# A change to a kernel

A Trainium2 kernel in raw Bass for eight cores. Each change is traced through the code before it is run; then its result is given, and at the end why.

## The inputs

From the reference program:

~~~python
D_MODEL = 1024
BATCH = 1
SEQ = 2048
DEPTH = 1
CHUNK = 64
CONV_WIDTH = 3
D_CONV = D_MODEL
CONV_GROUPS = 16
HEAD_DIM = 64
N_Q_HEADS = 16
N_KV_HEADS = 2
GQA_GROUP = N_Q_HEADS // N_KV_HEADS
D_ATTN = N_Q_HEADS * HEAD_DIM
D_KV = N_KV_HEADS * HEAD_DIM
WINDOW = 128
WINDOW_CHUNKS = WINDOW // CHUNK
RMS_EPS = 1e-6
NEG_INF = -1e30
SPLIT_SIZES = (D_CONV, D_CONV, D_CONV, D_CONV,
               D_ATTN, D_KV, D_KV, D_ATTN,
               D_MODEL, D_MODEL)
SPLIT_POINTS = tuple(int(v) for v in np.cumsum(SPLIT_SIZES)[:-1])
D_IN_PROJ = int(sum(SPLIT_SIZES))
kernel_name = "hybrid_shortconv_swa_sink_gated_merge"
_drawn_inputs = setup_inputs
def setup_inputs(seed: int = 0) -> dict:
    key = jax.random.key(seed)
    ks = jax.random.split(key, 10)
    x = jax.random.normal(ks[0], (BATCH, SEQ, D_MODEL), jnp.float32)
    norm_pre = 1.0 + 0.05 * jax.random.normal(ks[1], (DEPTH, D_MODEL), jnp.float32)
    w_in = jax.random.normal(ks[2], (DEPTH, D_MODEL, D_IN_PROJ), jnp.float32) * D_MODEL ** -0.5
    conv_w = jax.random.normal(ks[3], (DEPTH, CONV_WIDTH, D_CONV), jnp.float32) * CONV_WIDTH ** -0.5
    sinks = 0.5 * jax.random.normal(ks[4], (DEPTH, N_Q_HEADS), jnp.float32)
    w_proj_a = jax.random.normal(ks[5], (DEPTH, D_CONV, D_MODEL), jnp.float32) * D_CONV ** -0.5
    w_proj_b = jax.random.normal(ks[6], (DEPTH, D_ATTN, D_MODEL), jnp.float32) * D_ATTN ** -0.5
    w_out = jax.random.normal(ks[7], (DEPTH, D_MODEL, D_MODEL), jnp.float32) * D_MODEL ** -0.5
    norm_post = 1.0 + 0.05 * jax.random.normal(ks[8], (DEPTH, D_MODEL), jnp.float32)
    return {"x": x, "norm_pre": norm_pre, "w_in": w_in, "conv_w": conv_w, "sinks": sinks,
            "w_proj_a": w_proj_a, "w_proj_b": w_proj_b, "w_out": w_out, "norm_post": norm_post}
def setup_inputs(seed=0):
    import zlib
    import numpy as np
    out = dict(_drawn_inputs(seed))
    spreads = {}
    factors = {'sinks': 8.0}
    for name, (base, spread) in spreads.items():
        noise = np.random.default_rng([zlib.crc32(name.encode()), seed]).standard_normal(out[name].shape)
        drawn = base * np.exp(spread * noise) if base else spread * noise
        out[name] = __import__('jax').numpy.asarray(drawn.astype(out[name].dtype))
    for name, factor in factors.items():
        out[name] = (out[name] * factor).astype(out[name].dtype)
    return out
~~~

## The kernel

This version passes the check below. Parts that the changes do not touch are left out, as marked.

~~~python
from contextlib import ExitStack
import numpy as np
import concourse.bass as bass
from concourse import mybir
CORES = 8
P = 128
D = 1024
KT = D // P
SEQ = 2048
T = SEQ // CORES
NT = T // P
CHUNK = 64
NC = T // CHUNK
HALO = CHUNK
TH = HALO + T
HD = 64
NH = 16
GROUPS = 2
PAIRS = NH // 2
CW = 3
TC = T + CW - 1
SCALE = HD ** -0.5
EPS = 1e-6
NEG = -1e30
WIDE = 512
NWIDE = D // WIDE
PIECE = 1024
RAW, RING = 5, 8
HALVED = 3
X_PARTS = [(0, 1), (1, 2)] + [(k, k + 2) for k in range(2, KT, 2)]
ROWS_BEFORE = 5
WARM = 10
CHANNEL_MAJOR = ("q", "zb", "xa", "c", "za", "b")
CHUNKS = (
# ... lines 35 to 40 left out
TOKEN_MAJOR = ("ga", "pa", "gb", "pb")
JOBS, FIRST_JOB, PIECES = [], [], []
for chunk, (kind, at) in enumerate(CHUNKS):
# ... lines 44 to 48 left out
    elif kind in TOKEN_MAJOR:
        JOBS += [(kind, (at, t), first, t) for t in range(NT)]
        PIECES += [chunk] * 4
    else:
        JOBS += [(kind, at * 4 + n, first, n) for n in range(4)]
        PIECES += [chunk] * 4
FIRST_JOB.append(len(JOBS))
JOB = {(kind, tile): j for j, (kind, tile, _, _) in enumerate(JOBS)}
OUT_PIECE = len(PIECES)
PIECES += [len(CHUNKS)] * 4 + [len(CHUNKS) + 1] * 4
NPIECES = len(PIECES)
BLOCKS = [(HALO + t * P, HALO + (t + 1) * P) for t in range(NT)] + [(0, HALO)]
JOB_BANKS = 4
SCORE_BANK, TURN_BANK, VALUE_BANK = 4, 5, 6
EARLY_BANKS = (0, 1, 2, 3, VALUE_BANK, VALUE_BANK + 1)
EARLY = len(EARLY_BANKS)
JOB_BANK = [EARLY_BANKS[j] if j < EARLY else (j - EARLY) % JOB_BANKS for j in range(len(JOBS))]
DRAINED_WITH = [j + (kind in CHANNEL_MAJOR and n % 2 == 0) for j, (kind, _, _, n) in enumerate(JOBS)]
RELEASE = [(JOB_BANK[last], sum(DRAINED_WITH[i] == i and JOB_BANK[i] == JOB_BANK[last] for i in range(last + 1)))
           for last in DRAINED_WITH]
SIDE_BY_SIDE = {jobs[0]: jobs for jobs in (range(0, FIRST_JOB[1]), range(FIRST_JOB[1], EARLY), range(EARLY, EARLY + 2))}
NORM_JOB = 2
DRAINED_BESIDE = {0: [], 1: [], NORM_JOB: [0, 1], NORM_JOB + 1: [2, 3]}
DRAINED_BESIDE.update((j, [j]) for j in range(NORM_JOB + 2, len(JOBS)))
SPLIT_BESIDE = {**DRAINED_BESIDE, NORM_JOB: [], NORM_JOB + 1: [3, 1], 5: [], 11: [11, 5]}
NORM_AFTER = 5
TURN_V_AFTER = EARLY
PAIR_STEPS = [tuple(j + n for n in (0, 1, 2, 3, 4, 6, 7)) for j in (10, 19, 28, 35)] + [
    tuple(JOB["q", 4] + n for n in steps) for steps in
    ((2, 3, 4, 5, 6, 7, 8), (5, 6, 7, 8, 8, 9, 10), (8, 9, 10, 11, 11, 12, 13), (10, 11, 12, 13, 13, 14, 15))]
TURNS_BEFORE_SCORES = [sum(other[5] <= step[0] for other in PAIR_STEPS) for step in PAIR_STEPS]
SCORES_BEFORE_TURN = [sum(other[0] < step[5] for other in PAIR_STEPS) for step in PAIR_STEPS]
VALUE_STEPS = [tuple(PAIR_STEPS[s][-1] + n for n in (2, 4, 5)) for s in (1, 3)] + [
    (PAIR_STEPS[5][-1] + 1, PAIR_STEPS[5][-1] + 2, PAIR_STEPS[5][-1] + 3),
    (PAIR_STEPS[7][-1], PAIR_STEPS[7][-1] + 1, PAIR_STEPS[7][-1] + 2)]
SCORES_AFTER, MAX_AT, EXP_AT, SUM_AT, PROBS_AT, TURN_AFTER, TURNED_AT = (
    {j: s for s, j in enumerate(step)} for step in zip(*PAIR_STEPS))
VALUES_AFTER, ATTENDED_AT, UB_AT = ({j: i for i, j in enumerate(step)} for step in zip(*VALUE_STEPS))
GATES = [(kind, tile) for kind, tile, _, n in JOBS if kind in ("za", "zb") and n % 2 == 1]
FIRST_COUNTS = {1: (3, 1), 2: (1, 3, 0, 0)}
HI_COUNTS = {4: (1, 2, 1, 0), 2: (2, 2)}
LO_COUNTS = {4: (0, 2, 1, 1), 2: (1, 3)}
def splits(counts, ahead):
    beside = {j: [] for j in range(-1, len(JOBS))}
    for chunk in range(1, len(CHUNKS) + 1):
        pieces = [p for p in range(NPIECES) if PIECES[p] == chunk]
        jobs = range(FIRST_JOB[chunk - 1], FIRST_JOB[chunk])
        for j, n in zip(jobs, FIRST_COUNTS.get(chunk, counts[len(jobs)])):
            beside[j - ahead * (chunk in FIRST_COUNTS)] += pieces[:n]
            pieces = pieces[n:]
    return beside
HI_BESIDE = splits(HI_COUNTS, 1)
LO_BESIDE = splits(LO_COUNTS, 0)
def build_program():
    nc = bass.Bass("TRN2", target_bir_lowering=False)
    f32, f32r = mybir.dt.float32, mybir.dt.float32r
    ACT, ALU, AX = mybir.ActivationFunctionType, mybir.AluOpType, mybir.AxisListType
    def dram(name, shape, kind="ExternalInput"):
        return nc.dram_tensor(name, shape, f32, kind=kind).ap()
# ... lines 108 to 115 left out
    def sb(name, shape, dt=f32):
        return ctx.enter_context(nc.sbuf_tensor(name, shape, dt))
    def sem(name):
        return ctx.enter_context(nc.semaphore(name))
# ... lines 120 to 125 left out
    queries = sb("queries", [P, 4, NC, P], f32r)
    keys = sb("keys", [P, GROUPS, 2, TH], f32r)
    v_hi, v_lo = sb("v_hi", [P, NC, P], f32r), sb("v_lo", [P, NC, P], f32r)
    probs = sb("probs", [P, 2, NC, P])
# ... lines 130 to 160 left out
    bank = ctx.enter_context(nc.psum_tensor("bank", [P, 8, WIDE], f32))
# ... lines 162 to 173 left out
    bank_free = [sem(f"bank_free{n}") for n in range(8)]
    khi_ready, klo_ready, vT_done, vhi_ready, vlo_ready = map(
        sem, ("khi_ready", "klo_ready", "vT_done", "vhi_ready", "vlo_ready"))
    qhi_ready, tanh_ready, gate_ready = map(sem, ("qhi_ready", "tanh_ready", "gate_ready"))
    tap2_done, tap1_done, conv_done, gated_ready, tanh_normed = map(
        sem, ("tap2_done", "tap1_done", "conv_done", "gated_ready", "tanh_normed"))
    uahi_ready, ualo_ready = sem("uahi_ready"), sem("ualo_ready")
    scores_done, low_copied, scores_added, masked, max_ready, top_ready, negm_ready, exp_done = map(
        sem, ("scores_done", "low_copied", "scores_added", "masked", "max_ready", "top_ready", "negm_ready", "exp_done"))
    den_ready, rden_ready, probs_ready, pT_done, pthi_ready, ptlo_ready = map(
        sem, ("den_ready", "rden_ready", "probs_ready", "pT_done", "pthi_ready", "ptlo_ready"))
    values_done, attended, ubhi_ready, ublo_ready = map(sem, ("values_done", "attended", "ubhi_ready", "ublo_ready"))
    msum_ready, mT_done, mhi_ready, mlo_ready = map(sem, ("msum_ready", "mT_done", "mhi_ready", "mlo_ready"))
    rows_done, osq_done, oms_added, ors_ready, y_ready, res_added = map(
        sem, ("rows_done", "osq_done", "oms_added", "ors_ready", "y_ready", "res_added"))
    stored = sem("stored")
    def out_bank(t, begin, end):
        if (t, begin, end) == OUT_PARTS[-1]:
            return bank[:, SCORE_BANK, 0:end - begin]
        c = begin // WIDE
        return bank[:, OUT_BANK[t][c], begin - c * WIDE:end - c * WIDE]
    def f(ap):
        return ap.bitcast(f32)
    halves = (slice(0, PIECE // 2), slice(PIECE // 2, PIECE))
    def job_bank(j):
        return bank[:, JOB_BANK[j], :]
    def pair_banks(j, n):
        return bank[:, JOB_BANK[j] - 1:JOB_BANK[j] + 1, 0:n]
    def drained(j):
        return bank_free[RELEASE[j][0]], RELEASE[j][1]
    def frees(j):
        return bank_free[RELEASE[j][0]]
    def twice(ap):
        return ap.unsqueeze(1).to_broadcast([P, 2, ap.shape[1]])
    def piece_tile(ring, first, k, columns, wide=WIDE):
        per = PIECE // wide
        at = k % per * wide
        return ring[:, (first + k // per) % RING, at + columns.start:at + columns.stop]
    OUT_PARTS = [(0, 0, WIDE), (0, WIDE, D), (1, 0, WIDE), (1, WIDE, WIDE + WIDE // 2), (1, WIDE + WIDE // 2, D)]
    STORED_PARTS = [(t, begin, begin + WIDE) for t in range(NT) for begin in range(0, D, WIDE)]
    OUT_BANK = ((VALUE_BANK, VALUE_BANK + 1), (JOB_BANK[-4], JOB_BANK[-3]))
    values_bank = bank[:, VALUE_BANK:VALUE_BANK + 2, :].rearrange("p b (c g n) -> p (b c) g n", g=GROUPS, n=P)
    scores_banks = bank[:, SCORE_BANK:TURN_BANK + 1, :].rearrange("p b (c r n) -> p (b c) r n", r=2, n=P)
    ctx.enter_context(nc.allow_non_contiguous_dma(reason="small constants, once"))
    with ctx, nc.Block() as block:
        @block.sync
        def _(sp):
            def load_half(p, h):
                sp.dma_start(w_raw[:, p, halves[h]], pieces[p][:, halves[h]]).then_inc(half_loaded[2 * p + h], 16)
            def load(p):
                if p >= RAW:
                    sp.wait_ge(wlo_ready, p - RAW + 1)
                sp.dma_start(w_raw[:, p % RAW, :], pieces[p]).then_inc(raw_loaded[p % RAW], 16)
            for n, (begin, end) in enumerate(X_PARTS):
                tiles = slice(begin % 2, begin % 2 + end - begin)
                sp.dma_start(xt[:, begin:end, :], x_turned[begin // 2][:, tiles, :]).then_inc(x_loaded[n], 16)
                if begin % 2 == 0:
                    load_half(begin // 4, begin // 2 % 2)
# ... lines 232 to 239 left out
            for p in range(ROWS_BEFORE, NPIECES):
                load(p)
                if p == 2 * RING:
                    sp.dma_start(gpost[:, :], norm_post.to_broadcast([P, D])).then_inc(gpost_loaded, 16)
            for n, (t, begin, end) in enumerate(STORED_PARTS):
                sp.wait_ge(res_added, n + 1)
                sp.dma_start(out[t][:, begin:end], x_rows[:, t, begin:end]).then_inc(stored, 16)
            sp.wait_ge(stored, 16 * len(STORED_PARTS))
        @block.tensor
        def _(pe):
            def three(dst, stationary, moving, first, last):
                (s_hi, s_lo), (v_hi_, v_lo_) = stationary, moving
                for n, (s, v) in enumerate(((s_hi, v_hi_), (s_hi, v_lo_), (s_lo, v_hi_))):
                    mm = nc.tensor.matmul(dst, s, v, start=first and n == 0, stop=last and n == 2)
                return mm
            def channel_tile(j, k, tokens, wide=WIDE):
# ... lines 256 to 258 left out
                if n == 0 and k % per == 0:
                    pe.wait_ge(half_lo_ready if p < HALVED else wlo_ready, p + 1)
                if n == 0 and p < HALVED and k % per == per // 2:
                    pe.wait_ge(wlo_ready, p + 1)
                if j == 0:
                    pe.wait_ge(hlo_ready, k + 1)
                cols = slice(n * P, (n + 1) * P)
                return three(job_bank(j)[:, 0:tokens.stop - tokens.start],
                             [piece_tile(w, first, k, cols, wide) for w in (w_hi, w_lo)],
                             [h[:, k, tokens] for h in (h_hi, h_lo)], k == 0, k == KT - 1)
            def channel_job(j, tokens):
                for k in range(KT):
                    mm = channel_tile(j, k, tokens)
                mm.then_inc(job_done, 1)
            def channel_jobs(jobs, tokens, wide=WIDE):
                for k in range(KT):
                    for j in jobs:
                        mm = channel_tile(j, k, tokens, wide)
                        if k == KT - 1:
                            mm.then_inc(job_done, 1)
                    if NORM_JOB in jobs and k == NORM_AFTER:
                        norm_spread()
            def token_job(j, first, t, halves, at):
                for k in range(KT):
                    if t == 0 and k % 2 == 0:
                        pe.wait_ge(wlo_ready, first + k // 2 + 1)
                    mm = three(job_bank(j), [u[:, k, at + t * P:at + (t + 1) * P] for u in halves],
                               [piece_tile(w, first, k, slice(0, WIDE)) for w in (w_hi, w_lo)], k == 0, k == KT - 1)
                mm.then_inc(job_done, 1)
            def values_turned():
                pe.wait_ge(*drained(JOB["v", 0]))
                for c in range(NC):
                    mm = nc.tensor.transpose(bank[:, TURN_BANK, c * P:(c + 1) * P],
                                             v_turned[:, c * CHUNK:(c + 2) * CHUNK], ident[:, :])
                mm.then_inc(vT_done, 1)
            def scores(s):
                pe.wait_ge(*drained(JOB["q", s]))
                pe.wait_ge(klo_ready, 1)
                if s:
                    pe.wait_ge(scores_added, s)
                else:
                    pe.wait_ge(rstd2_ready, 1)
                    pe.wait_ge(vlo_ready, 1)
                if TURNS_BEFORE_SCORES[s]:
                    pe.wait_ge(ptlo_ready, TURNS_BEFORE_SCORES[s])
                for c in range(NC):
                    mm = nc.tensor.matmul(scores_banks[:, c, :, :], queries[:, s % 4, c, :],
                                          keys[:, s % GROUPS, :, c * CHUNK:(c + 2) * CHUNK], start=True, stop=True)
                mm.then_inc(scores_done, 1)
            def probs_turned(s):
                pe.wait_ge(probs_ready, s + 1)
                if s:
                    pe.wait_ge(ptlo_ready, s)
                pe.wait_ge(scores_added, SCORES_BEFORE_TURN[s])
                for c in range(NC):
                    mm = nc.tensor.transpose(bank[:, TURN_BANK, c * P:(c + 1) * P], probs[:, s % 2, c, :], ident[:, :])
                mm.then_inc(pT_done, 1)
            def values(i):
                pe.wait_ge(ptlo_ready, 2 * i + 2)
                if i:
                    pe.wait_ge(attended, i)
                else:
                    for j in range(JOB_BANKS, EARLY):
                        pe.wait_ge(*drained(j))
                for c in range(NC):
                    mm = three(values_bank[:, c, :, :], [v[:, c, :] for v in (v_hi, v_lo)],
                               [pt[:, :, c, :] for pt in (pt_hi, pt_lo)], True, True)
                mm.then_inc(values_done, 1)
            def merged_turned(c, t):
                n = c * NT + t
                pe.wait_ge(msum_ready, n + 1)
                if n >= 2:
                    pe.wait_ge(mlo_ready, n - 1)
                for k in range(4):
                    at = c * WIDE + k * P
                    mm = nc.tensor.transpose(bank[:, SCORE_BANK + n % 2, k * P:(k + 1) * P],
                                             merged[:, t, at:at + P], ident[:, :])
                mm.then_inc(mT_done, 1)
            def norm_spread():
                pe.wait_ge(xrs_ready, 1)
                for n, (begin, end) in enumerate(BLOCKS):
                    mm = nc.tensor.matmul(bank[:, SCORE_BANK, begin:end], x_rstd[:, n:n + 1].to_broadcast([P, P]),
                                          ident[:, 0:end - begin], start=True, stop=True)
                pe.wait_ge(twin_ready, 1)
                for n in range(2):
                    mm = nc.tensor.matmul(bank[:, SCORE_BANK, TH + n:TH + NC:2], twin[:, n, :], x_rstd[:, 0:NT],
                                          start=True, stop=True)
                mm.then_inc(rstd_spread, 1)
            pe.wait_ge(ident_ready, 1)
            for _ in range(WARM):
                nc.tensor.matmul(bank[:, TURN_BANK, 0:P], ident[:, :], ident[:, :], start=True, stop=True)
            for j, (kind, tile, first, n) in enumerate(JOBS):
                for i in SIDE_BY_SIDE.get(j, [j]):
                    if JOB_BANK[i] in JOB_BANK[:i]:
                        pe.wait_ge(*drained(max(o for o in range(i) if JOB_BANK[o] == JOB_BANK[i])))
                if j in SIDE_BY_SIDE:
                    if kind == "v":
                        channel_jobs(SIDE_BY_SIDE[j], slice(0, TH), 2 * P)
                    else:
                        channel_jobs(SIDE_BY_SIDE[j], slice(HALO, TH))
                elif j < EARLY + 2:
                    pass
                elif kind in ("xa", "c"):
# ... lines 362 to 366 left out
                elif kind == "pa":
                    pe.wait_ge(ualo_ready, KT // 2)
                    token_job(j, first, n, (ua_hi, ua_lo), 0)
                else:
                    pe.wait_ge(ublo_ready, PAIRS // 2)
                    token_job(j, first, n, (ub_hi, ub_lo), 0)
                if j == TURN_V_AFTER:
# ... lines 374 to 382 left out
                if (kind, tile) == ("gb", (1, 0)):
                    merged_turned(0, 1)
            def out_part(t, begin, end, half):
                c = begin // WIDE
                for k in range(half * 4, half * 4 + 4):
                    p = OUT_PIECE + half * 4 + c * 2 + k % 4 // 2
                    pe.wait_ge(wlo_ready, p + 1)
                    pe.wait_ge(mlo_ready, half * NT + t + 1)
                    at = k % 2 * WIDE - c * WIDE
                    cols = slice(at + begin, at + end)
                    mm = three(out_bank(t, begin, end), [m[:, k, t * P:(t + 1) * P] for m in (m_hi, m_lo)],
                               [w[:, p % RING, cols] for w in (w_hi, w_lo)], k == 0, k == KT - 1)
                return mm
            pe.wait_ge(attended, PAIRS // 2)
            for j in (len(JOBS) - 4, len(JOBS) - 3):
                pe.wait_ge(*drained(j))
            for t, begin, end in OUT_PARTS:
                if end - begin == WIDE:
                    out_part(t, begin, end, 0)
                if (t, begin) == (0, 0):
                    merged_turned(1, 1)
            for t, begin, end in OUT_PARTS:
                if end - begin < WIDE:
                    out_part(t, begin, end, 0)
                out_part(t, begin, end, 1).then_inc(rows_done, 1)
        @block.scalar
        def _(act):
            A = nc.scalar
            def split_half_hi(p, h):
                act.wait_ge(half_loaded[2 * p + h], 16)
                A.activation(w_hi[:, p, halves[h]], w_raw[:, p, halves[h]], ACT.Copy).then_inc((half_hi_ready, whi_ready)[h], 1)
            def split_hi(p):
                if p < HALVED:
                    split_half_hi(p, 0)
                    split_half_hi(p, 1)
                    return
                act.wait_ge(raw_loaded[p % RAW], 16 * (p // RAW + (p % RAW >= HALVED)))
                if p >= RING:
                    act.wait_ge(job_done, FIRST_JOB[PIECES[p - RING] + 1])
                A.activation(w_hi[:, p % RING, :], w_raw[:, p % RAW, :], ACT.Copy).then_inc(whi_ready, 1)
            def copy_low(s):
                act.wait_ge(scores_done, s + 1)
                if s >= 2:
                    act.wait_ge(pT_done, s - 1)
                A.activation(probs[:, s % 2, :, :], scores_banks[:, :, 1, :], ACT.Copy).then_inc(low_copied, 1)
            def exponentials(s):
                act.wait_ge(negm_ready, s + 1)
                for c in range(NC):
                    A.activation(probs[:, s % 2, c, :], probs[:, s % 2, c, :], ACT.Exp, bias=negm[:, c:c + 1],
                                 scale=q_scale[:, c:c + 1], accum_out=esum[:, c:c + 1])
                A.activation(esink[:, :], negm[:, :], ACT.Exp, bias=sink[:, s:s + 1]).then_inc(exp_done, 1)
            def probabilities(s):
                act.wait_ge(rden_ready, s + 1)
                for c in range(NC):
                    i_ = A.activation(probs[:, s % 2, c, :], probs[:, s % 2, c, :], ACT.Copy, scale=rden[:, c:c + 1])
                i_.then_inc(probs_ready, 1)
            def probs_hi(s):
                act.wait_ge(pT_done, s + 1)
                if s >= 2:
                    act.wait_ge(values_done, s // 2)
                A.activation(pt_hi[:, s % 2, :, :].rearrange("p c n -> p (c n)"), bank[:, TURN_BANK, :],
                             ACT.Copy).then_inc(pthi_ready, 1)
            def ub_high(i):
                act.wait_ge(attended, i + 1)
                A.activation(ub_hi[:, 2 * i:2 * i + 2, :], gate_b[:, 2 * i:2 * i + 2, :], ACT.Copy,
                             scale=0.5).then_inc(ubhi_ready, 1)
            def merged_hi(c, t):
                n = c * NT + t
                act.wait_ge(mT_done, n + 1)
                A.activation(m_hi[:, c * 4:c * 4 + 4, t * P:(t + 1) * P],
                             bank[:, SCORE_BANK + n % 2, :].rearrange("p (k n) -> p k n", n=P), ACT.Copy,
                             scale=0.5).then_inc(mhi_ready, 1)
            def x_norm():
                for n, rows in enumerate([x_rows[:, t, :] for t in range(NT)] + [halo_rows]):
                    act.wait_ge(rows_loaded[n], 16)
                    squared = y[:, n, :] if n < NT else halo_rows
                    i_ = A.activation(squared, rows, ACT.Square, scale=D ** -0.5,
                                      accum_out=x_sq[0:rows.shape[0], n:n + 1])
                i_.then_inc(xsq_done, 1)
            def norm_forms():
                A.activation(q_scale[:, :], bank[:, SCORE_BANK, TH:TH + NC], ACT.Copy, scale=SCALE)
                A.activation(q_nscale[:, :], bank[:, SCORE_BANK, TH:TH + NC], ACT.Copy, scale=-SCALE)
                A.activation(half_rstd[:, :], x_rstd[:, :], ACT.Copy, scale=0.5)
                A.activation(rstd2[:, :], bank[:, SCORE_BANK, 0:TH], ACT.Square).then_inc(rstd2_ready, 1)
            def act_part(j, kind, tile):
                if DRAINED_WITH[j] != j:
                    return
                if kind == "k":
                    act.wait_ge(*drained(j))
                    for g in range(GROUPS):
                        for half in range(2):
                            i_ = A.activation(keys[half * HD:(half + 1) * HD, g, 0, :], k_normed[g * HD:(g + 1) * HD, :],
                                              ACT.Copy)
                    i_.then_inc(khi_ready, 1)
                elif kind == "q":
# ... lines 478 to 481 left out
                    for a in range(2):
                        r = slice(a * HD, (a + 1) * HD)
                        A.activation(queries[r, tile % 4 - 1:tile % 4 + 1, :, a * CHUNK:(a + 1) * CHUNK], q[r],
                                     ACT.Copy).then_inc(qhi_ready, 1)
                elif kind in ("zb", "za"):
                    act.wait_ge(*drained(j))
                    n = GATES.index((kind, tile))
                    if n > 0:
                        act.wait_ge(gate_ready, n)
                    A.activation(gates[:, 0:2, :], gates[:, 2:4, :], ACT.Tanh, scale=0.5).then_inc(tanh_ready, 1)
                elif kind in ("ga", "gb"):
# ... lines 493 to 497 left out
                    else:
                        before, at = {("ga", 1): ("pa", 0), ("gb", 0): ("pa", 1), ("gb", 1): ("pb", 0)}[kind, c]
                        act.wait_ge(*drained(JOB[before, (at, t)]))
                    A.activation(tanh_wide[:, t, :], job_bank(j), ACT.Tanh, scale=half_rstd[:, t:t + 1]).then_inc(frees(j), 1)
                    if kind == "ga":
                        act.wait_ge(*drained(j))
                        A.activation(tanh_wide[:, t, :], tanh_wide[:, t, :], ACT.Copy,
                                     scale=x_rstd[:, t:t + 1]).then_inc(tanh_normed, 1)
            act.dma_start(consts[:, :], small).then_inc(consts_loaded, 16)
            act.wait_ge(consts_loaded, 16)
            for k in range(KT):
                act.wait_ge(x_loaded[max(n for n, (begin, _) in enumerate(X_PARTS) if begin <= k)], 16)
                A.activation(h_hi[:, k, :], xt[:, k, :], ACT.Copy, scale=gpre[:, k:k + 1]).then_inc(hhi_ready, 1)
                if k % 2 == 0:
                    split_half_hi(k // 4, k // 2 % 2)
# ... lines 513 to 515 left out
            for j, (kind, tile, first, n) in enumerate(JOBS):
# ... lines 517 to 526 left out
                if j == TURN_V_AFTER + 1:
                    act.wait_ge(vT_done, 1)
                    A.activation(v_hi[:, :, :].rearrange("p c n -> p (c n)"), bank[:, TURN_BANK, :],
                                 ACT.Copy).then_inc(vhi_ready, 1)
                before, at_before = JOBS[j - 1][0:2]
                if before == "c" and at_before % 2 == 1:
                    act.wait_ge(*drained(j - 1))
                    if at_before >= 4:
                        act.wait_ge(ualo_ready, (at_before - 4) // 2 + 1)
# ... lines 536 to 538 left out
                if before == "b" and at_before % 2 == 1:
                    act.wait_ge(*drained(j - 1))
                    A.activation(ua_hi[:, at_before - 1:at_before + 1, :], conv[:, at_before % 4 - 1:at_before % 4 + 1, :],
                                 ACT.Copy, scale=0.5).then_inc(uahi_ready, 1)
                if kind == "pb" and tile == (1, 0):
                    merged_hi(0, 1)
                if kind == "gb" and tile == (1, 0):
                    merged_hi(0, 0)
                if j == NORM_JOB:
                    act.wait_ge(rstd_spread, 1)
                    A.activation(rstd[:, :], bank[:, SCORE_BANK, 0:TH], ACT.Copy).then_inc(rstd_ready, 1)
                for p in HI_BESIDE[j]:
                    split_hi(p)
# ... lines 552 to 561 left out
            merged_hi(1, 1)
            for n, (t, begin, end) in enumerate(OUT_PARTS):
                act.wait_ge(rows_done, n + 1)
                A.activation(merged[:, t, begin:end], out_bank(t, begin, end), ACT.Square, scale=D ** -0.5,
                             accum_out=out_sq[:, n:n + 1]).then_inc(osq_done, 1)
        @block.vector
        def _(dve):
            V = nc.vector
            def split_half_lo(p, h):
                dve.wait_ge((half_hi_ready, whi_ready)[h], p + 1)
                V.tensor_tensor(w_lo[:, p, halves[h]], w_raw[:, p, halves[h]], f(w_hi[:, p, halves[h]]),
                                ALU.subtract).then_inc((half_lo_ready, wlo_ready)[h], 1)
            def split_lo(p):
                if p < HALVED:
                    split_half_lo(p, 0)
                    split_half_lo(p, 1)
                    return
                dve.wait_ge(whi_ready, p + 1)
                V.tensor_tensor(w_lo[:, p % RING, :], w_raw[:, p % RAW, :], f(w_hi[:, p % RING, :]),
                                ALU.subtract).then_inc(wlo_ready, 1)
            def maxima(s, step):
                if step == 0:
                    dve.wait_ge(low_copied, s + 1)
                    V.tensor_tensor(probs[:, s % 2, :, :], scores_banks[:, :, 0, :], probs[:, s % 2, :, :],
                                    ALU.add).then_inc(scores_added, 1)
                elif step == 1:
                    dve.wait_ge(scores_added, s + 1)
                    V.tensor_scalar(probs[:, s % 2, 0, 0:CHUNK], probs[:, s % 2, 0, 0:CHUNK], halo_mask, None,
                                    ALU.add).then_inc(masked, 1)
                    dve.wait_ge(masked, s + 1)
                    V.tensor_reduce(mx[:, :], probs[:, s % 2, :, :], AX.X, ALU.max).then_inc(max_ready, 1)
                elif step == 2:
                    dve.wait_ge(max_ready, s + 1)
                    V.tensor_tensor(top[:, :], mx[:, :], q_nscale[:, :], ALU.mult).then_inc(top_ready, 1)
                else:
                    dve.wait_ge(top_ready, s + 1)
                    V.tensor_scalar(negm[:, :], top[:, :], nsink[:, s:s + 1], None, ALU.min).then_inc(negm_ready, 1)
            def sums(s, step):
                if step == 0:
                    dve.wait_ge(exp_done, s + 1)
                    V.tensor_tensor(den[:, :], esum[:, :], esink[:, :], ALU.add).then_inc(den_ready, 1)
                else:
                    dve.wait_ge(den_ready, s + 1)
                    V.reciprocal(rden[:, :], den[:, :]).then_inc(rden_ready, 1)
            def probs_lo(s):
                dve.wait_ge(pthi_ready, s + 1)
                V.tensor_tensor(pt_lo[:, s % 2, :, :].rearrange("p c n -> p (c n)"), bank[:, TURN_BANK, :],
                                f(pt_hi[:, s % 2, :, :]).rearrange("p c n -> p (c n)"), ALU.subtract).then_inc(ptlo_ready, 1)
            def attend(i):
                dve.wait_ge(values_done, i + 1)
                dve.wait_ge(gate_ready, GATES.index(("zb", 2 * i + 1)) + 1)
                for g in range(GROUPS):
                    r = slice(g * HD, (g + 1) * HD)
                    gate = gate_b[r, 2 * i:2 * i + 2, :].rearrange("p a (c n) -> p c a n", n=CHUNK)
                    got = values_bank[r, :, g, :].rearrange("p c (a n) -> p c a n", a=2)
                    i_ = V.tensor_tensor(gate, got, gate, ALU.mult)
                i_.then_inc(attended, 1)
            def ub_low(i):
                dve.wait_ge(ubhi_ready, i + 1)
                V.scalar_tensor_tensor(ub_lo[:, 2 * i:2 * i + 2, :], gate_b[:, 2 * i:2 * i + 2, :], 0.5,
                                       f(ub_hi[:, 2 * i:2 * i + 2, :]), ALU.mult, ALU.subtract).then_inc(ublo_ready, 1)
            def convolve(last):
                for i in (last - 1, last):
                    dve.wait_ge(tap2_done, i + 1)
                    V.scalar_tensor_tensor(conv[:, i % 4, :], cx[:, i % 4, 1:1 + T], taps[:, 1, i:i + 1], conv[:, i % 4, :],
                                           ALU.mult, ALU.add).then_inc(tap1_done, 1)
                for i in (last - 1, last):
                    dve.wait_ge(tap1_done, i + 1)
                    V.scalar_tensor_tensor(conv[:, i % 4, :], cx[:, i % 4, 0:T], taps[:, 0, i:i + 1], conv[:, i % 4, :],
                                           ALU.mult, ALU.add).then_inc(conv_done, 1)
            def ua_low(i):
                dve.wait_ge(uahi_ready, i // 2 + 1)
                V.scalar_tensor_tensor(ua_lo[:, i - 1:i + 1, :], conv[:, i % 4 - 1:i % 4 + 1, :], 0.5,
                                       f(ua_hi[:, i - 1:i + 1, :]), ALU.mult, ALU.subtract).then_inc(ualo_ready, 1)
            def merged_lo(c, t):
                n = c * NT + t
                dve.wait_ge(mhi_ready, n + 1)
                V.scalar_tensor_tensor(m_lo[:, c * 4:c * 4 + 4, t * P:(t + 1) * P],
                                       bank[:, SCORE_BANK + n % 2, :].rearrange("p (k n) -> p k n", n=P), 0.5,
                                       f(m_hi[:, c * 4:c * 4 + 4, t * P:(t + 1) * P]), ALU.mult,
                                       ALU.subtract).then_inc(mlo_ready, 1)
            def x_mean():
                dve.wait_ge(xsq_done, 1)
                V.tensor_scalar(x_ms[:, :], x_sq[:, :], EPS, None, ALU.add).then_inc(xms_ready, 1)
            def first_part(j, kind, tile):
                if kind in ("q", "ga", "gb") or DRAINED_WITH[j] != j:
                    return
                n = JOBS[j][3]
                pair = slice(n - 1, n + 1)
                dve.wait_ge(job_done, j + 1)
                if kind == "v":
                    dve.wait_ge(rstd_ready, 1)
                    V.tensor_tensor(v_turned[:, :], job_bank(j)[:, 0:TH], rstd[:, :], ALU.mult).then_inc(frees(j), 1)
                elif kind == "k":
                    V.tensor_tensor(k_normed[:, :], job_bank(j)[:, 0:TH], rstd[:, :], ALU.mult).then_inc(frees(j), 1)
                elif kind in ("zb", "za"):
                    before = [gate for gate, _ in GATES[:GATES.index((kind, tile))]]
                    if before and before[-1] == "za":
                        dve.wait_ge(gated_ready, before.count("za"))
                    elif before:
                        dve.wait_ge(gate_ready, len(before))
                    V.tensor_tensor(gates[:, 2:4, :], pair_banks(j, T), twice(rstd[:, HALO:]), ALU.mult).then_inc(frees(j), 1)
                elif kind == "xa":
                    dve.wait_ge(rstd2_ready, 1)
                    V.tensor_tensor(xa_s[:, pair, :], pair_banks(j, TC), twice(rstd2[:, TH - TC:]), ALU.mult).then_inc(frees(j), 1)
                elif kind == "c":
                    dve.wait_ge(*drained(JOB["xa", tile]))
                    V.tensor_tensor(cx[:, pair, :], pair_banks(j, TC), xa_s[:, pair, :], ALU.mult).then_inc(frees(j), 1)
                elif kind == "b":
                    dve.wait_ge(gated_ready, tile // 2 + 1)
                    V.tensor_tensor(conv[:, pair, :], pair_banks(j, T), conv[:, pair, :], ALU.mult).then_inc(frees(j), 1)
                else:
                    c, t = tile
                    cols = slice(c * WIDE, (c + 1) * WIDE)
                    if kind == "pa":
                        dve.wait_ge(tanh_normed, c * NT + t + 1)
                        V.scalar_tensor_tensor(merged[:, t, cols], tanh_wide[:, t, :], x_rstd[:, t:t + 1], job_bank(j),
                                               ALU.add, ALU.mult).then_inc(frees(j), 1)
                    else:
                        dve.wait_ge(*drained(JOB["gb", tile]))
                        V.scalar_tensor_tensor(part_b[:, t, :], tanh_wide[:, t, :], 1.0, job_bank(j),
                                               ALU.add, ALU.mult).then_inc(frees(j), 1)
                        dve.wait_ge(*drained(j))
                        V.tensor_tensor(merged[:, t, cols], merged[:, t, cols], part_b[:, t, :],
                                        ALU.add).then_inc(msum_ready, 1)
# ... lines 687 to 712 left out
            def third_part(j, kind, tile):
                if kind != "za" or tile % 2 == 0:
                    return
                dve.wait_ge(gate_ready, GATES.index((kind, tile)) + 1)
                dve.wait_ge(conv_done, tile + 1)
                pair = slice(tile % 4 - 1, tile % 4 + 1)
                V.tensor_tensor(conv[:, pair, :], conv[:, pair, :], gates[:, 2:4, :], ALU.mult).then_inc(gated_ready, 1)
# ... lines 720 to 728 left out
            for j, (kind, tile, first, n) in enumerate(JOBS):
# ... lines 730 to 756 left out
                    merged_lo(0, 0)
                for d in before:
                    if JOBS[d][0] != "q":
                        second_part(d, *JOBS[d][0:2])
                if j in MAX_AT:
                    maxima(MAX_AT[j], 2)
                for d in before:
                    third_part(d, *JOBS[d][0:2])
                if j in MAX_AT:
                    maxima(MAX_AT[j], 3)
                for d in DRAINED_BESIDE[j]:
                    first_part(d, *JOBS[d][0:2])
                if j == TURN_V_AFTER + 4:
                    dve.wait_ge(vhi_ready, 1)
                    V.tensor_tensor(v_lo[:, :, :].rearrange("p c n -> p (c n)"), bank[:, TURN_BANK, :],
                                    f(v_hi[:, :, :]).rearrange("p c n -> p (c n)"), ALU.subtract).then_inc(vlo_ready, 1)
                if kind == "pb" and tile == (1, 0):
                    merged_lo(0, 1)
            for p in range(OUT_PIECE + 4, NPIECES):
                split_lo(p)
                if p == OUT_PIECE + 5:
                    merged_lo(1, 0)
                if p == OUT_PIECE + 6:
                    merged_lo(1, 1)
            dve.wait_ge(gpost_loaded, 16)
            for n, (t, begin, end) in enumerate(OUT_PARTS):
                first = [part[0] for part in OUT_PARTS].index(t)
                last = n + 1 == len(OUT_PARTS) or OUT_PARTS[n + 1][0] != t
# ... lines 785 to 788 left out
                elif n > first:
                    dve.wait_ge(oms_added, n - t - 1)
                    V.tensor_tensor(out_ms[:, t:t + 1], out_ms[:, t:t + 1], out_sq[:, n:n + 1], ALU.add).then_inc(oms_added, 1)
                V.tensor_tensor(y[:, t, begin:end], out_bank(t, begin, end), gpost[:, begin:end], ALU.mult).then_inc(y_ready, 1)
                if last:
                    dve.wait_ge(ors_ready, t + 1)
                    dve.wait_ge(y_ready, n + 1)
                    for t_, begin, end in STORED_PARTS:
                        if t_ == t:
                            V.scalar_tensor_tensor(x_rows[:, t, begin:end], y[:, t, begin:end], out_rstd[:, t:t + 1],
                                                   x_rows[:, t, begin:end], ALU.mult, ALU.add).then_inc(res_added, 1)
        @block.gpsimd
        def _(pool):
            G = nc.gpsimd
# ... lines 803 to 814 left out
            for t in range(NT):
                pool.wait_ge(oms_added, sum(part[0] <= t for part in OUT_PARTS) - t - 1)
                G.tensor_tensor(out_rstd[:, t:t + 1], out_ms[:, t:t + 1], mhalf[:, 0:1], ALU.pow).then_inc(ors_ready, 1)
    return nc
# ... lines 819 to 829 left out
    def cut(w):
        per = PIECE // w.shape[1]
        return list(w.reshape(-1, per, P, w.shape[1]).transpose(0, 2, 1, 3).reshape(-1, P, PIECE))
# ... lines 833 to 842 left out
    def by_partition(vector):
        return vector.reshape(-1, P).T
# ... lines 845 to 850 left out
    for core in range(CORES):
# ... lines 852 to 862 left out
def kernel(x, norm_pre, w_in, conv_w, sinks, w_proj_a, w_proj_b, w_out, norm_post):
    from concourse.bass_utils import run_bass_kernel_spmd
    maps = lay_out({"x": x, "norm_pre": norm_pre, "w_in": w_in, "conv_w": conv_w, "sinks": sinks,
                    "w_proj_a": w_proj_a, "w_proj_b": w_proj_b, "w_out": w_out, "norm_post": norm_post})
    res = run_bass_kernel_spmd(build_program(), maps, core_ids=list(range(CORES)))
    return np.concatenate([res.results[core]["out"].reshape(T, D) for core in range(CORES)]).reshape(1, SEQ, D)
~~~

## The check

Each version is built for the chip and then run in the instruction-level simulator with its race detector on. The run must end, and the outputs must be finite and agree with the reference within bounds. A version can fail by a data race, a semaphore race, a deadlock, NaN or inf, wrong values, a read of memory that it has not written, or a refusal by the build. The simulator fills memory that was never written with NaN and refuses most reads of bytes that still belong to an earlier tile.

## Change 1, to the kernel above

~~~diff
--- before.py
+++ after.py
@@ -75,12 +75,12 @@
 TURN_V_AFTER = EARLY
 PAIR_STEPS = [tuple(j + n for n in (0, 1, 2, 3, 4, 6, 7)) for j in (10, 19, 28, 35)] + [
     tuple(JOB["q", 4] + n for n in steps) for steps in
-    ((2, 3, 4, 5, 6, 7, 8), (5, 6, 7, 8, 8, 9, 10), (8, 9, 10, 11, 11, 12, 13), (10, 11, 12, 13, 13, 14, 15))]
-TURNS_BEFORE_SCORES = [sum(other[5] <= step[0] for other in PAIR_STEPS) for step in PAIR_STEPS]
-SCORES_BEFORE_TURN = [sum(other[0] < step[5] for other in PAIR_STEPS) for step in PAIR_STEPS]
-VALUE_STEPS = [tuple(PAIR_STEPS[s][-1] + n for n in (2, 4, 5)) for s in (1, 3)] + [
+    ((2, 3, 4, 5, 6, 8, 9), (5, 6, 7, 8, 8, 10, 11), (8, 9, 10, 11, 11, 12, 13), (10, 11, 12, 13, 13, 14, 15))]
+VALUE_STEPS = [tuple(PAIR_STEPS[s][-1] + n for n in steps) for s, steps in ((1, (1, 2, 4)), (3, (0, 1, 3)))] + [
     (PAIR_STEPS[5][-1] + 1, PAIR_STEPS[5][-1] + 2, PAIR_STEPS[5][-1] + 3),
     (PAIR_STEPS[7][-1], PAIR_STEPS[7][-1] + 1, PAIR_STEPS[7][-1] + 2)]
+VALUES_BEFORE_SCORES = [sum(values[0] < step[0] for values in VALUE_STEPS) for step in PAIR_STEPS]
+SCORES_BEFORE_VALUES = [sum(step[0] <= values[0] for step in PAIR_STEPS) for values in VALUE_STEPS]
 SCORES_AFTER, MAX_AT, EXP_AT, SUM_AT, PROBS_AT, TURN_AFTER, TURNED_AT = (
     {j: s for s, j in enumerate(step)} for step in zip(*PAIR_STEPS))
 VALUES_AFTER, ATTENDED_AT, UB_AT = ({j: i for i, j in enumerate(step)} for step in zip(*VALUE_STEPS))
@@ -213,7 +213,8 @@
     STORED_PARTS = [(t, begin, begin + WIDE) for t in range(NT) for begin in range(0, D, WIDE)]
     OUT_BANK = ((VALUE_BANK, VALUE_BANK + 1), (JOB_BANK[-4], JOB_BANK[-3]))
     values_bank = bank[:, VALUE_BANK:VALUE_BANK + 2, :].rearrange("p b (c g n) -> p (b c) g n", g=GROUPS, n=P)
-    scores_banks = bank[:, SCORE_BANK:TURN_BANK + 1, :].rearrange("p b (c r n) -> p (b c) r n", r=2, n=P)
+    scores_banks = bank[:, SCORE_BANK:VALUE_BANK + 1:VALUE_BANK - SCORE_BANK, :].rearrange("p b (c r n) -> p b c r n", r=2, n=P)
+    pair_probs = probs[:, :, :, :].rearrange("p s (b c) n -> p s b c n", b=2)
     ctx.enter_context(nc.allow_non_contiguous_dma(reason="small constants, once"))
     with ctx, nc.Block() as block:
         @block.sync
@@ -298,18 +299,18 @@
                     pe.wait_ge(scores_added, s)
                 else:
                     pe.wait_ge(rstd2_ready, 1)
-                    pe.wait_ge(vlo_ready, 1)
-                if TURNS_BEFORE_SCORES[s]:
-                    pe.wait_ge(ptlo_ready, TURNS_BEFORE_SCORES[s])
+                if VALUES_BEFORE_SCORES[s]:
+                    pe.wait_ge(attended, VALUES_BEFORE_SCORES[s])
                 for c in range(NC):
-                    mm = nc.tensor.matmul(scores_banks[:, c, :, :], queries[:, s % 4, c, :],
+                    mm = nc.tensor.matmul(scores_banks[:, c // 2, c % 2, :, :], queries[:, s % 4, c, :],
                                           keys[:, s % GROUPS, :, c * CHUNK:(c + 2) * CHUNK], start=True, stop=True)
                 mm.then_inc(scores_done, 1)
             def probs_turned(s):
                 pe.wait_ge(probs_ready, s + 1)
                 if s:
                     pe.wait_ge(ptlo_ready, s)
-                pe.wait_ge(scores_added, SCORES_BEFORE_TURN[s])
+                else:
+                    pe.wait_ge(vlo_ready, 1)
                 for c in range(NC):
                     mm = nc.tensor.transpose(bank[:, TURN_BANK, c * P:(c + 1) * P], probs[:, s % 2, c, :], ident[:, :])
                 mm.then_inc(pT_done, 1)
@@ -320,6 +321,7 @@
                 else:
                     for j in range(JOB_BANKS, EARLY):
                         pe.wait_ge(*drained(j))
+                pe.wait_ge(scores_added, SCORES_BEFORE_VALUES[i])
                 for c in range(NC):
                     mm = three(values_bank[:, c, :, :], [v[:, c, :] for v in (v_hi, v_lo)],
                                [pt[:, :, c, :] for pt in (pt_hi, pt_lo)], True, True)
@@ -424,7 +426,7 @@
                 act.wait_ge(scores_done, s + 1)
                 if s >= 2:
                     act.wait_ge(pT_done, s - 1)
-                A.activation(probs[:, s % 2, :, :], scores_banks[:, :, 1, :], ACT.Copy).then_inc(low_copied, 1)
+                A.activation(pair_probs[:, s % 2, :, :, :], scores_banks[:, :, :, 1, :], ACT.Copy).then_inc(low_copied, 1)
             def exponentials(s):
                 act.wait_ge(negm_ready, s + 1)
                 for c in range(NC):
@@ -582,7 +584,7 @@
             def maxima(s, step):
                 if step == 0:
                     dve.wait_ge(low_copied, s + 1)
-                    V.tensor_tensor(probs[:, s % 2, :, :], scores_banks[:, :, 0, :], probs[:, s % 2, :, :],
+                    V.tensor_tensor(pair_probs[:, s % 2, :, :, :], scores_banks[:, :, :, 0, :], pair_probs[:, s % 2, :, :, :],
                                     ALU.add).then_inc(scores_added, 1)
                 elif step == 1:
                     dve.wait_ge(scores_added, s + 1)
@@ -766,7 +768,7 @@
                     maxima(MAX_AT[j], 3)
                 for d in DRAINED_BESIDE[j]:
                     first_part(d, *JOBS[d][0:2])
-                if j == TURN_V_AFTER + 4:
+                if j == TURN_V_AFTER + 5:
                     dve.wait_ge(vhi_ready, 1)
                     V.tensor_tensor(v_lo[:, :, :].rearrange("p c n -> p (c n)"), bank[:, TURN_BANK, :],
                                     f(v_hi[:, :, :]).rearrange("p c n -> p (c n)"), ALU.subtract).then_inc(vlo_ready, 1)
~~~

### Trace

1. The diff, hunk by hunk.
 - Step tables: pairs 4 and 5 turn and are copied out one job later. The values of pairs 0/1 and 2/3 move earlier. `TURNS_BEFORE_SCORES` and `SCORES_BEFORE_TURN` give way to `VALUES_BEFORE_SCORES` and `SCORES_BEFORE_VALUES`.
 - `scores_banks`: banks 4,5 become 4,6, with one more dimension. `pair_probs` is a matching view of `probs`.
 - `scores(s)`: the waits on `vlo_ready` (s = 0) and `ptlo_ready` go; a wait on `attended` comes. The output index becomes `c // 2, c % 2`.
 - `probs_turned`: the `scores_added` wait goes; a `vlo_ready` wait comes at s = 0.
 - `values(i)`: a `scores_added` wait is added.
 - `copy_low` and `maxima` step 0 use the new views.
 - The `v_lo` subtraction moves from j = 10 to j = 11.

2. Are the new operands legal? `bank[:, 4:7:2, :]` gives banks 4 and 6, inside 8. The rearrange gives [P, 2, 2, 2, 128], so 512 = 2·2·128. `scores_banks[:, :, :, 1, :]` is the partition plus three free dimensions. `attend` already gives a VectorE `tensor_tensor` three free dimensions (`p c a n`). Each scores matmul still writes 256 fp32 columns within one bank. `pair_probs` names the same `probs` bytes, split 4 = 2·2. The add has one PSUM input and one SBUF input. All are legal.

3. After the warm-up matmuls, bank 5 now holds only turned tiles until the merge. The V turn after job 6 is read by `v_hi` at j = 7 and by `v_lo` at j = 11. `probs_turned(0)` runs after job 16 behind `pe.wait_ge(vlo_ready, 1)`; later ones wait `ptlo_ready` at s. Does `values(0)` read `v_lo` safely? PE passed the `vlo_ready` wait in `probs_turned(0)`, so it does. Dropping the scores wait on `ptlo_ready` is covered for bank 5, since scores no longer write there. `probs` reuse is held by `copy_low`'s `pT_done` at s - 1.

4. Bank 6 between scores and values. Let Q be `JOB["q", 4]`. Scores start at 10, 19, 28, 35, Q+2, Q+5, Q+8, Q+10. Values start at 26+1 = 27, 42+0 = 42, Q+11+1 = Q+12, and Q+15. `values(0)` waits `scores_added` ≥ 2; this covers the ScalarE read too, because the add waits `low_copied`. `scores(2)` at 28 waits `attended` ≥ 1, which is `attend(0)` on VectorE at j = 28, behind `values_done` from PE at 27. `values(2)` waits `scores_added` ≥ 8, produced at Q+11. These pairs close.

5. Can the moved steps deadlock? `values(1)` after job 42 waits `ptlo_ready` ≥ 4, made by VectorE in iteration 42; the last values step already had that zero offset. `copy_low(6)` needs `pT_done` ≥ 5, the turn of pair 4 after job Q+8, which needs `probs_ready` 5 from Q+6. `copy_low(7)` needs the turn of pair 5 at Q+10, which needs `ptlo_ready` ≥ 5 from Q+9. `probs_hi(6)` at Q+13 needs `values_done` ≥ 3, given at Q+12. No cycle appears in the printed waits. The calls inside the ScalarE and VectorE loops are partly left out.

6. Who used bank 6 before `scores(0)`? `EARLY_BANKS = (0, 1, 2, 3, 6, 7)`, so `JOB_BANK[4] = 6` and `JOB_BANK[5] = 7`. Chunk 0 is the two jobs that the 2·P-wide side-by-side branch runs (v and k). Jobs 2 to 5 are then likely q tiles 0 to 3, and `values(0)` already guards jobs 4 and 5 with `for j in range(JOB_BANKS, EARLY): pe.wait_ge(*drained(j))`. Job 4 is q tile 2, drained together with job 5: `DRAINED_WITH[4] = 5` and `RELEASE[4] = (7, 1)`. So bank 6 is free only when `bank_free[7]` reaches 1.

7. What does PE wait for before writing bank 6 in `scores(0)`, after job 10? `drained(JOB["q", 0])` is `RELEASE[2]`, that is `bank_free[3]` ≥ 1, the first q pair. The others are `klo_ready` ≥ 1, `rstd2_ready` ≥ 1, and no `attended` wait, as `VALUES_BEFORE_SCORES[0]` is 0. Bank reuse by jobs 6 to 10 waits for earlier users of banks 0 to 3: job 8 for job 2's release, job 10 for job 6's. None names `bank_free[7]`. The explicit wait sits in `values(0)`, after job 27.

8. Does engine order cover it indirectly? Within one VectorE or ScalarE queue a later increment covers earlier work, since the Trainium skill's PSUM page calls those queues strict FIFO and ties engine-attached updates to completion. If the second q pair were drained in iteration 5 or 6, the release of jobs 6,7 at j = 7, which job 10 waits for, would stand behind it. The table says otherwise: `SPLIT_BESIDE = {**DRAINED_BESIDE, ..., 5: [], 11: [11, 5]}`. The split of job 5, which reads pair banks 6 and 7 into `queries[:, 2:4]`, is taken out of iteration 5 and placed in iteration 11, after the entry for job 11. The loops that consume the table and the start of the q branch in `act_part` are left out, but q is never drained in `first_part`, and this entry serves only to postpone it.

9. Order at the collision: PE runs job 10, then `scores(0)`, whose c = 2 and c = 3 matmuls write bank 6 columns 0 to 511 with `start=True`. Job 4's unread result occupies columns 0 to 255 of that bank. The ScalarE high copy of q tiles 2,3 belongs to iteration 11, and the VectorE low subtraction follows that copy. PE waits for neither. Could the removed wait have mattered? The old `vlo_ready` wait came from j = 10, also before this split; the old layout was safe because scores wrote banks 4 and 5. The new bank choice makes the fault.

10. Consequence: PE's write to bank 6 and the reads of q tile 2 from bank 6 have no ordering edge. The PSUM page also says a TensorE write against a ScalarE or VectorE read of one bank and quadrant raises a collision, and that semaphores must guard by bank. If the write lands first, query tile 2 is built from score data, so values would be wrong as well.

11. Remaining places. `merged_turned` uses banks 4 and 5 only after `msum_ready`; its `pb` job needs `ublo_ready` ≥ 4, hence the last attend and `ptlo_ready` 8. Output parts in banks 6 and 7 wait `attended` ≥ 4, behind `scores_added` ≥ 8. Both close.

12. Weighing: the views, the values/scores handshakes and the bank 5 guards hold. The fault is `scores(0)` writing bank 6 while `bank_free[7]` is not awaited and the split of job 5 is postponed to iteration 11. The race detector should meet this unordered PSUM access first, ahead of the wrong values behind it. The remaining doubt is the left-out use of `SPLIT_BESIDE`. The forecast is a data race.

Verdict before the run: it fails with a data race (chance of passing: 8 in 100).

### Result

The version failed with a data race.

~~~text
PsumBankConflict: PSUM bank conflict (core 0): DVE READ(bank) and the earlier Activation READ(bank) both use PSUM bank 6, partitions 0-31, and nothing orders them: the earlier instruction is Activation instruction #48 and engine DVE is only synchronized with Activation instructions through #45.
Prior Instruction I-2509 : ACT Activation out=[dt.float32r@queries_set+1024:[[2048, 64], [128, 8], [1, 64]]] in=[dt.float32@bank_set+3072:[[4096, 64], [512, 2], [1, 256]], 0, 1, 0] func=ActivationFunctionType.Copy  update:S[qhi_ready]++1
Current Instruction I-3049 : DVE TensorTensor out=[dt.float32@probs_set:[[1024, 128], [1, 512]]] in=[dt.float32@bank_set+2048:[[4096, 128], [1024, 2], [256, 2], [1, 128]], dt.float32@probs_set:[[1024, 128], [1, 512]]] op=AluOpType.add  update:S[scores_added]++1
~~~

## Trying a fix

Steps 6 to 9 found it: Activation #48, I-2509, is job 5's split into `queries` +1024. DVE I-3049 adds pair 0's scores from bank 6 too, ordered only through #45. A wait alone would likely deadlock behind `copy_low(0)`; the split must also come earlier.

~~~diff
--- before.py
+++ after.py
@@ -71,5 +71,5 @@
 DRAINED_BESIDE = {0: [], 1: [], NORM_JOB: [0, 1], NORM_JOB + 1: [2, 3]}
 DRAINED_BESIDE.update((j, [j]) for j in range(NORM_JOB + 2, len(JOBS)))
-SPLIT_BESIDE = {**DRAINED_BESIDE, NORM_JOB: [], NORM_JOB + 1: [3, 1], 5: [], 11: [11, 5]}
+SPLIT_BESIDE = {**DRAINED_BESIDE, NORM_JOB: [], NORM_JOB + 1: [3, 1]}
 NORM_AFTER = 5
 TURN_V_AFTER = EARLY
@@ -300,4 +300,5 @@
                 else:
                     pe.wait_ge(rstd2_ready, 1)
+                    pe.wait_ge(*drained(EARLY - 1))
                 if VALUES_BEFORE_SCORES[s]:
                     pe.wait_ge(attended, VALUES_BEFORE_SCORES[s])
~~~

Job 5 is split beside itself, well before the scores after job 10, and `scores(0)` waits for `bank_free[7]` to reach 1. The count is unchanged, since only job 5 releases bank 7, and q pairs keep their order. The main risk is a left-out loop that consumes `SPLIT_BESIDE` differently and deadlocks, or a second conflict hidden behind the first. Both look less likely than a pass. Chance of passing: 85 in 100.

The patched version passed the check.

The run confirms that the earlier split and the wait together cure the fault. The patched version was not run on a chip. Neither hunk was tested alone, so the deadlock with the wait alone stays unproven; it rests on left-out lines, as does where `SPLIT_BESIDE` is consumed. With the split early, the wait may be redundant. The patch gives up the postponement to iteration 11 and keeps the change's step tables and banks.

## Why change 1 failed

The rule comes from the message and agrees with the PSUM page: two engines using one bank and quadrant need an order between them, even read against read. Before the change, scores used banks 4 and 5, and `values(0)` awaited the release of jobs 4 and 5.

A chip would be harmed: the page measured collisions for ScalarE-read with VectorE-read, and query tile 2 is overwritten before it is split.

The trace in hindsight. The forecast was right. Steps 6 to 8 decided it.

Step 10 is false: "have no ordering edge". PE's write is ordered before Activation #48, since `copy_low(0)` waits for `scores_done` and stands at or before #45. That part is a certain overwrite; the reported pair is two reads, ScalarE against VectorE. Step 12 inherits the wrong pair.

The doubt over the left-out use of `SPLIT_BESIDE` is settled as far as the failing version goes: the copy of q tiles 2 and 3 comes after `copy_low(0)` on ScalarE. Step 9's low subtraction rests on left-out lines. The patched version leaves the places swept in steps 3 to 5 and 11 as the change made them, and its run shows no fault in them.

To carry over. When a result moves to another PSUM bank, find that bank's last readers, including postponed ones, and check that the new writer is ordered after them, by a wait for their release or through another wait that covers it. Then check that the releasing read is not queued behind a wait for that same writer.
